# A change to a kernel

A Trainium2 kernel in raw Bass. Each change is traced through the code before it is run; then its result is given, and at the end why.

## The inputs

From the reference program:

~~~python
D_MODEL = 1024
BATCH = 1
SEQ = 512
DEPTH = 2
DEC_BATCH = 8
DEC_SEQ = 1
PAST_LEN = 4096
PAGE_SIZE = 128
D_MIX = 2 * D_MODEL
CONV_WIDTH = 4
CHUNK = 64
NORM_EPS = 1e-6
SSD_WIDTH = D_MIX // 2
SSD_HEAD_DIM = 64
SSD_HEADS = SSD_WIDTH // SSD_HEAD_DIM
SSD_GROUPS = 2
SSD_HPG = SSD_HEADS // SSD_GROUPS
SSD_STATE = 128
SSD_CONV_DIM = SSD_WIDTH + 2 * SSD_GROUPS * SSD_STATE
RET_WIDTH = D_MIX // 4
RET_HEADS = 4
RET_HEAD_DIM = RET_WIDTH // RET_HEADS
ROPE_BASE = 10000.0
LRU_WIDTH = D_MIX // 4
LRU_BLOCKS = 8
LRU_BLOCK_DIM = LRU_WIDTH // LRU_BLOCKS
LRU_C = 8.0
IN_WIDTH = SSD_WIDTH + SSD_CONV_DIM + SSD_HEADS + 4 * RET_WIDTH + 2 * LRU_WIDTH
PEER_KEYS = 128
PEER_EXPERTS = PEER_KEYS * PEER_KEYS
PEER_HEADS = 8
PEER_TOPK = 16
PEER_QUERY_DIM = 256
PEER_HALF = PEER_QUERY_DIM // 2
PEER_TOKEN_BLOCK = 256
kernel_name = 'hymba_ssd_retnet_rglru_peer_step'
~~~

The reference program's inputs, by name, type and shape:

~~~text
x_prompt: float32 [1, 512, 1024]
x_sample: float32 [8, 1, 1024]
state_ssd: float32 [2, 8, 16, 128, 64]
state_ssd_conv: float32 [2, 8, 3, 1536]
state_ret: float32 [2, 8, 4, 128, 128]
state_lru: float32 [2, 8, 512]
state_lru_conv: float32 [2, 8, 3, 512]
norm1_w: float32 [2, 1024]
w_in: float32 [2, 1024, 5648]
ssd_conv_w: float32 [2, 4, 1536]
ssd_conv_b: float32 [2, 1536]
ssd_dt_bias: float32 [2, 16]
ssd_a_log: float32 [2, 16]
ssd_d: float32 [2, 16]
ssd_norm_w: float32 [2, 1024]
lru_conv_w: float32 [2, 4, 512]
lru_conv_b: float32 [2, 512]
lru_wa: float32 [2, 8, 64, 64]
lru_ba: float32 [2, 512]
lru_wi: float32 [2, 8, 64, 64]
lru_bi: float32 [2, 512]
lru_lambda: float32 [2, 512]
w_out: float32 [2, 2048, 1024]
norm2_w: float32 [2, 1024]
peer_wq: float32 [2, 1024, 2048]
peer_keys: float32 [2, 8, 2, 128, 128]
peer_u: float32 [2, 16384, 1024]
peer_v: float32 [2, 16384, 1024]
final_norm_w: float32 [1024]
~~~

## The kernel

This version passes the check below. Parts that the changes do not touch are left out, as marked.

~~~python
from contextlib import ExitStack
import numpy as np
import concourse.bass as bass
from concourse import mybir
F32 = mybir.dt.float32
U32 = mybir.dt.uint32
ACT = mybir.ActivationFunctionType
ALU = mybir.AluOpType
AX = mybir.AxisListType
DEPTH, D, SEQ, NS = 2, 1024, 512, 8
T = SEQ + NS
HALF = T // 2
PAST = 4096
EPS = 1e-6
KT = D // 128
H_SSD, P_SSD, N_SSD = 16, 64, 128
H_RET, D_RET = 4, 128
KEYS, H_PEER, TOPK = 128, 8, 16
HC = 2 * H_PEER
SLOTS = H_PEER * TOPK
CH = 128
NCH = SEQ // CH
XBC, XR, KV, Q, Z, G, GATE = 0, 12, 16, 24, 28, 36, 40
NT = 44
Y_SSD, Y_RET, MIX = 16, 24, 28
UNITS = NT + 16 + 16
RING = 4
TILES_L = 1 + NT + 8 + 16
TT = T // 5
NBLK = T // TT
UBUF = 6
VBUF = 10
GRP = 2
NG = SLOTS // GRP
EXPERTS = KEYS * KEYS
ND = 4
STEPS = 73
EXP_AT = 76
ROWS_AT = 32
C_N1, C_N2, C_CW, C_CB, C_D, C_NW, C_BA, C_BI, C_LAM, NCOL = 0, 8, 16, 80, 96, 104, 112, 116, 120, 124
K_COS, K_SIN, K_PERM, K_ID, K_MASK, K_DM, K_GAM, K_TE, K_IOTA, K_ONE, K_FW, NCST = np.cumsum(
    [0, T, T, 128, 128, 128, 4 * CH, 4 * CH, 4, 128, 128, 8]).tolist()
CHEAD = 16
GAMMA_CH = [float((1.0 - 2.0 ** (-5 - h)) ** CH) for h in range(H_RET)]
GAMMA = [float(1.0 - 2.0 ** (-5 - h)) for h in range(H_RET)]
SCALE = D_RET ** -0.5
def decoder_step(nc, x, w, wdt, keys, u_tab, v_tab, cols, heads, cbuf, h0, wblk, s_ssd, s_ret, cst,
                 y, o_ssd_p, o_ret_p, o_tail, o_cbuf, o_lru, o_ssd_s, o_ret_s):
    with ExitStack() as ctx:
        def sb(name, shape):
            return ctx.enter_context(nc.sbuf_tensor(name, shape, F32))
        def sem(name):
            return ctx.enter_context(nc.semaphore(name))
# ... lines 54 to 56 left out
        C = sb("C", [128, NCST])
        mask = ctx.enter_context(nc.sbuf_tensor("mask", [128, 2, 128], mybir.dt.bfloat16))
# ... lines 59 to 68 left out
        c8 = sb("c8", [128, 6, 4])
        nA = sb("nA", [H_SSD, 1])
        PN = NT * T
        AN = PN + 11360
        AR = sb("AR", [128, AN])
        P = AR[:, 0:PN].rearrange("p (i t) -> p i t", t=T)
        top = [PN]
        def take(shape):
            n = int(np.prod(shape))
            ap = AR[:, top[0]:top[0] + n]
            top[0] += n
            assert top[0] <= AN, (top[0], AN)
            if len(shape) == 2:
                ap = ap.rearrange("p (a b) -> p a b", b=shape[1])
            if len(shape) == 3:
                ap = ap.rearrange("p (a b c) -> p a b c", b=shape[1], c=shape[2])
            return ap
# ... lines 86 to 98 left out
        S = take((H_SSD, P_SSD))
        Sr = take((H_RET, D_RET))
        top[0] = PN
# ... lines 102 to 106 left out
        top[0] = PN
        RW = H_SSD * P_SSD + H_SSD + H_RET * D_RET
# ... lines 109 to 111 left out
        sr_s_t = [take((H_RET, D_RET)) for _ in range(RING)]
        ab_s = take((H_SSD,))
        sdt = take((H_SSD,))
        rows_kept = take((4, T))
        R_CUM, R_NCUM, R_DT, R_TE = range(4)
        def row(i):
            return (rows_kept[0:H_SSD, i, :] if i < 4 else rows_tmp[0:H_SSD, i - 4, :])
        top[0] = PN + T
        rr, la, lt = (take((4, T)) for _ in range(3))
        top[0] = 0
# ... lines 122 to 132 left out
        pick = take((2, SLOTS))
# ... lines 134 to 140 left out
        dots = take((SLOTS,))
        act_d = take((SLOTS,))
        cf = take((SLOTS,))
        u_buf = [take((D,)) for _ in range(UBUF)]
        v_buf = [take((D,)) for _ in range(VBUF - RING)]
        v_buf += [ring[:, i, :, :].rearrange("p b c -> p (b c)") for i in range(RING)]
        PS = ctx.enter_context(nc.psum_tensor("PS", [128, 8, 512], F32))
        ident, ones = C[:, K_ID:K_ID + 128], C[:, K_ONE:K_ONE + 128]
        iota = C[:, K_IOTA:K_IOTA + 128]
        def halves(bank):
            return PS[:, bank:bank + 2, 0:HALF]
        def two(ap):
            return ap.rearrange("p (h t) -> p h t", h=2)
        def hs(i):
            return slice(i * HALF, (i + 1) * HALF)
# ... lines 156 to 160 left out
        raw, dt_raw = sem("raw"), sem("dt_raw")
        conv, act_x, mixin = sem("conv"), sem("act_x"), sem("mixin")
        rot_p, rot_x = sem("rot_p"), sem("rot_x")
# ... lines 164 to 168 left out
        ck_seg, ck_exp, ck_m = sem("ck_seg"), sem("ck_exp"), sem("ck_m")
        ck_y, ck_yr, ck_ye = sem("ck_y"), sem("ck_yr"), sem("ck_ye")
        ck_st, ck_S, st_p = sem("ck_st"), sem("ck_S"), sem("st_p")
        s_t, s_tk = sem("s_t"), sem("s_tk")
        s_rm, s_bc, s_new = sem("s_rm"), sem("s_bc"), sem("s_new")
        s_y, s_ye = sem("s_y"), sem("s_ye")
        ld_s, st_s = ([sem(f"{n}_s{i}") for i in range(RING)] for n in ("ld", "st"))
# ... lines 176 to 179 left out
        states_out, small_out = sem("states_out"), sem("small_out")
# ... lines 181 to 184 left out
        ld_ur = [sem(f"ld_ur{i}") for i in range(UBUF)]
        ld_vr = [sem(f"ld_vr{i}") for i in range(VBUF)]
        e_dot, e_act, e_cf, e_dg, e_mm = (sem(f"e_{n}") for n in ("dot", "act", "cf", "dg", "mm"))
        y_cp, y_tp, m_acc = sem("y_cp"), sem("y_tp"), sem("m_acc")
        st_y = sem("st_y")
        passed = sem("passed")
        v_seq, a_seq = sem("v_seq"), sem("a_seq")
        def apart(eng):
            eng.sem_inc(passed, 1)
        class Order:
            def __init__(self, eng, s):
                self.eng, self.s, self.n, self.settled = eng, s, 0, 0
            def restart(self):
                assert self.settled == self.n
                apart(self.eng)
                self.eng.sem_clear(self.s)
                self.n = self.settled = 0
            def mark(self, ins):
                ins.then_inc(self.s, 1)
                self.n += 1
            def settle(self):
                self.eng.wait_ge(self.s, self.n)
                self.settled = self.n
            def then(self, ins):
                self.mark(ins)
                self.settle()
        block = ctx.enter_context(nc.Block())
        @block.sync
        def _(sp):
            sp.dma_start(xT[:, :, :], x).then_inc(ld_x, 16)
            sp.dma_start(C[:, :], cst).then_inc(ld_x, 16)
            for s, n in ((w_free, RING), (pj_free, 2)):
                sp.sem_inc(s, n)
            for s in (small_out, states_out, ck_seg, ck_S, ck_ye, ck_st, ck_m, s_new, s_ye, s_bc, act_x, rot_x, *st_s):
                sp.sem_inc(s, 1)
            for l in range(DEPTH):
                def load_unit(g, s):
                    sp.dma_start(ring[:, s, :, :], w[l, g * RING + s]).then_inc(ld_w[s], 16)
                G_IN, G_OUT, freed, tiles = NT // RING, 4, (NT + 16) * l, l * TILES_L + NT + 1
                if l > 0:
                    sp.wait_ge(e_mm, l * NBLK * SLOTS)
                with sp.Fori(0, G_IN) as g:
                    for s in range(RING):
                        sp.wait_ge(w_free, freed + g * RING + s + 1)
                        load_unit(g, s)
                for g in range(G_OUT + 1):
                    for s in range(RING):
                        if g == 0:
                            sp.wait_ge(w_free, freed + NT + s + 1)
                        elif g % 2:
                            sp.wait_ge(w_half, l * KT + (g // 2) * RING + s + 1)
                        else:
                            sp.wait_ge(pj, tiles + (g // 2 - 1) * RING + s + 1)
                        load_unit(G_IN + g, s)
                with sp.Fori(1, 4) as g:
                    for s in range(RING):
                        sp.wait_ge(w_free, freed + NT + g * RING + s + 1)
                        load_unit(g + G_IN + G_OUT, s)
            sp.wait_ge(n_h, KT * (2 * DEPTH + 1))
            sp.dma_start(y, hT[:, :, :]).then_inc(st_y, 16)
            sp.wait_ge(st_y, 16)
        @block.gpsimd
        def _(pool):
            for l in range(DEPTH):
# ... lines 249 to 251 left out
                for dst, src in ((col[:, :], cols[l]), (head[:, :], heads[l]), (cb[:, :, :, :], cbuf[l]),
                                 (lru0[:, :, :], h0[l]), (blk[:, :, :], wblk[l]), (wd[:, :, :], wdt[l])):
                    pool.dma_start(dst, src).then_inc(ld_small, 16)
                pool.wait_ge(act_x, 16 * l + 16 + 1)
                pool.wait_ge(rot_x, 8 * l + 8 + 1)
                pool.wait_ge(dt_r, l + 1)
                apart(pool)
                with pool.Fori(0, NS // RING) as i:
                    for b in range(RING):
                        pool.wait_ge(st_s[b], 32 * (l * (NS // RING) + i) + 1)
                        apart(pool)
                        pool.dma_start(st_s_t[b], s_ssd[l, i * RING + b]).then_inc(ld_s[b], 16)
                        pool.dma_start(sr_s_t[b], s_ret[l, i * RING + b]).then_inc(ld_s[b], 16)
                pool.wait_ge(ck_0, l + 1)
                apart(pool)
                with pool.Fori(0, NCH) as c:
                    pool.wait_ge(ck_seg, 4 * (l * NCH + c) + 1)
                    rows = hT[0:H_SSD, 0:4, 0:SEQ].rearrange("p i (c j) -> p i c j", j=CH)
                    pool.tensor_copy(crow[0:H_SSD, :, :], rows[:, :, c, :]).then_inc(ck_r, 1)
                pool.wait_ge(ck_S, 7 * NCH * (l + 1) + 1)
                apart(pool)
                pool.dma_start(o_ssd_p[l], S.rearrange("p a b -> p (a b)")).then_inc(st_p, 16)
# ... lines 274 to 283 left out
                pool.dma_start(o_lru[l], lruo[:, :, :]).then_inc(st_small, 16)
                pool.wait_ge(x_mid, KT * l + KT)
                apart(pool)
                pool.dma_start(kT, keys[l]).then_inc(ld_keys, 16)
                pool.wait_ge(st_small, 48 * l + 48)
                pool.sem_inc(small_out, 1)
                for t in range(NBLK):
                    n = l * NBLK + t
                    pool.wait_ge(q_idx, n + 1)
                    for s in range(SLOTS):
                        g = n * SLOTS + s
                        row_at = bass.IndirectOffsetOnAxis(idx[t % 2][0:TT, s:s + 1], 0)
                        if g >= UBUF:
                            pool.wait_ge(e_dot, g - UBUF + 1)
                        pool.indirect_dma_start(u_buf[g % UBUF][0:TT], None, u_tab, row_at).then_inc(ld_ur[g % UBUF], 16)
                        if g >= VBUF:
                            pool.wait_ge(e_mm, g - VBUF + 1)
                        if s < RING:
                            pool.wait_ge(w_free, (l + 1) * (NT + 16) + RING)
                        pool.indirect_dma_start(v_buf[g % VBUF][0:TT], None, v_tab, row_at).then_inc(ld_vr[g % VBUF], 16)
            pool.wait_ge(st_p, 32 * DEPTH)
            pool.wait_ge(st_small, 48 * DEPTH)
        @block.tensor
        def _(pe):
            mm = pe.matmul
            def sums(src, bank, done, base):
                for k in range(KT):
                    pe.wait_ge(done, base + k + 1)
                    for h in range(2):
                        last = mm(PS[:, bank + h, 0:HALF], ones, src[:, k, hs(h)], start=(k == 0), stop=(k == KT - 1))
                return last
            def unit(l, g, s, b, k0, k1, src, first=True, final=True, normed=None):
                pe.wait_ge(ld_w[s], (l * (UNITS // RING) + g) * 16 + 16)
                for h in range(2):
                    for k in range(8):
                        if normed is not None and h == 0:
                            pe.wait_ge(n_h, normed + k + 1)
                        last = mm(PS[:, 2 * b + h, 0:HALF], ring[:, s, k, :], src[:, k0 + k, hs(h)],
                                  start=(first and k == 0), stop=(final and k == 7), skip_group_check=True)
                return last
            pe.wait_ge(ld_x, 32)
            for l in range(DEPTH):
                tile0 = l * TILES_L
                sums(hT, 0, n_sq, 2 * l * KT).then_inc(n_ss, 1)
                pe.wait_ge(ld_small, 96 * l + 96)
                pe.wait_ge(pj_free, tile0 + 1)
                for h in range(2):
                    for k in range(KT):
                        if h == 0:
                            pe.wait_ge(n_h, 2 * l * KT + k + 1)
                        last = mm(PS[0:H_SSD, 6 + h, 0:HALF], wd[:, k, :], hT[:, k, hs(h)], start=(k == 0), stop=(k == KT - 1))
                last.then_inc(pj, 1)
                def project(g, s):
                    pe.wait_ge(pj_free, tile0 + g * RING + s + 2)
                    unit(l, g, s, s % 2, 0, 8, hT).then_inc(pj, 1)
                with pe.Fori(0, 7) as g:
                    for s in range(RING):
                        project(g, s)
                for i in range(4):
                    project(7, i)
                    pe.wait_ge(raw, 28 * l + 28)
                    for j, t0 in enumerate((KV, Q)):
                        pe.wait_ge(rot_x, l * 8 + i * 2 + 1)
                        for h in range(2):
                            last = mm(PS[:, 4 + 2 * j + h, 0:HALF], C[:, K_PERM:K_PERM + 128],
                                      P[:, t0 + i, hs(h)], start=True, stop=True)
                        last.then_inc(rot_p, 1)
                pe.wait_ge(act_x, 16 * l + 16 + 1)
                pe.wait_ge(rot_x, 8 * l + 8 + 1)
                pe.wait_ge(dt_r, l + 1)
                for i in range(8):
# ... lines 355 to 427 left out
                    def outputs(q):
                        pe.wait_ge(ck_m, 12 * it + 3 * q + 3 + 1)
                        if q == 0:
                            pe.wait_ge(ck_tok, 4 * it + 3)
                        for r in range(4):
                            h = 4 * q + r
                            p0 = 64 * (h % 2)
                            o = PS[p0:p0 + 64, h // 8, (h // 2 % 4) * CH:(h // 2 % 4 + 1) * CH]
                            mm(o, vdt[:, h, :], dec[:, q % 2, r, :], start=True, stop=False, skip_group_check=True)
                            last = mm(o, S[:, h, :], ec[:, q % 2, r, :], start=False, stop=True, skip_group_check=True)
                        last.then_inc(ck_y, 1)
# ... lines 439 to 492 left out
                def scores(t):
                    n = l * NBLK + t
                    pe.wait_ge(q_sc, n)
                    for j in range(HC):
                        last = mm(PS[0:TT, 4 + j // 4, (j % 4) * KEYS:(j % 4 + 1) * KEYS], qT[:, j, t * TT:(t + 1) * TT], kT[:, j, :],
                                  start=True, stop=True)
                    last.then_inc(q_s, 1)
                def token_rows(t):
                    n = l * NBLK + t
                    if n > 0:
                        pe.wait_ge(x_cp, n)
                    if n > 1:
                        pe.wait_ge(m_acc, 2 * (n - 1))
                    for k in range(KT):
                        last = pe.transpose(PS[0:TT, 2 + k // 4, (k % 4) * 128:(k % 4 + 1) * 128], hT[:, k, t * TT:(t + 1) * TT], ident)
                    last.then_inc(x_tp, 1)
                def feature_rows(t):
                    n = l * NBLK + t
                    pe.wait_ge(y_cp, n + 1)
                    if t < NBLK - 1:
                        pe.wait_ge(x_cp, n + 2)
                    for k in range(KT):
                        last = pe.transpose(PS[:, 2 + k // 4, (k % 4) * TT:(k % 4 + 1) * TT], y_tok[0:TT, k * 128:(k + 1) * 128], C[0:TT, K_ID:K_ID + TT])
                    last.then_inc(y_tp, 1)
# ... lines 517 to 539 left out
        def _(act):
            A = act.activation
            own = Order(act, a_seq)
            def norm(m, ready, base, step):
                for k in range(KT):
                    if base + k * step > 0:
                        act.wait_ge(ready, base + k * step)
                    A(hT[:, k, :], xT[:, k, :], ACT.Square).then_inc(n_sq, 1)
                act.wait_ge(n_ss, m + 1)
                A(two(rs), halves(0), ACT.Sqrt, bias=eps[:, 0:1], scale=1.0 / D).then_inc(n_rt, 1)
            act.wait_ge(ld_x, 32)
            act.wait_ge(dt_q, 1)
            for l in range(DEPTH):
# ... lines 553 to 555 left out
                act.wait_ge(pj, tile0 + 1)
                A(two(dtr[0:H_SSD, :]), PS[0:H_SSD, 6:8, 0:HALF], ACT.Copy).then_inc(dt_raw, 1)
                def take_tile(g, s, func, done):
                    act.wait_ge(pj, tile0 + g * RING + s + 2)
                    own.then(A(two(P[:, g * RING + s, :]), halves(2 * (s % 2)), func))
                    act.sem_inc(pj_free, 1)
                    act.sem_inc(w_free, 1)
                    act.sem_inc(done, 1)
                def activate(g, s, func):
                    act.wait_ge(conv, 16 * l + g * RING + s + 1)
                    A(P[:, g * RING + s, :], cv[:, s % 2, :], func).then_inc(act_x, 1)
                def group_loop(a, b, func, done, post=None, post_func=None):
                    with act.Fori(a, b) as g:
                        own.restart()
                        for s in range(RING):
                            take_tile(g, s, func, done)
                            if post is not None:
                                activate(g - post, s, post_func)
                act.sem_inc(pj_free, 1)
                group_loop(0, 1, ACT.Copy, raw)
# ... lines 576 to 580 left out
                act.wait_ge(dt_q, 2 * l + 3)
                A(row(R_TE)[:, 0:SEQ], row(R_TE)[:, 0:SEQ], ACT.Exp).then_inc(dt_e, 1)
                A(row(R_CUM)[:, SEQ:T], row(4)[:, SEQ:T], ACT.Exp).then_inc(dt_e, 1)
                group_loop(2, 5, ACT.Copy, raw, 2, ACT.Silu)
                group_loop(5, 6, ACT.Copy, raw, 2, ACT.Copy)
                group_loop(6, 7, ACT.Copy, raw)
                group_loop(7, 8, ACT.Silu, mixin)
                with act.Fori(0, NS // RING) as i:
                    own.restart()
                    for s in range(RING):
                        n = l * NS + i * RING + s
                        take_tile(i + 8, s, ACT.Silu, mixin)
                        act.wait_ge(s_y, n + 1)
                        A(P[:, Y_SSD:Y_SSD + 12, bass.ds(i * RING + s + SEQ, 1)], PS[:, 7, H_SSD:H_SSD + 12].unsqueeze(2), ACT.Copy).then_inc(s_ye, 1)
                        act.dma_start(o_ssd_s[l, i * RING + s], st_s_t[s].rearrange("p a b -> p (a b)")).then_inc(st_s[s], 16)
                        act.dma_start(o_ret_s[l, i * RING + s], sr_s_t[s].rearrange("p a b -> p (a b)")).then_inc(st_s[s], 16)
                group_loop(10, 11, ACT.Gelu, mixin)
                act.wait_ge(act_x, 16 * l + 16 + 1)
                apart(act)
                act.wait_ge(rot_x, 8 * l + 8 + 1)
                apart(act)
                with act.Fori(0, NCH) as c:
# ... lines 603 to 668 left out
                def take_scores(t):
                    n = l * NBLK + t
                    act.wait_ge(q_s, n + 1)
                    A(s_sb[0:TT, :, :].rearrange("p a b -> p (a b)"), PS[0:TT, 4:8, :].rearrange("p a b -> p (a b)"), ACT.Copy).then_inc(q_sc, 1)
                def take_tokens(t):
                    n = l * NBLK + t
                    act.wait_ge(x_tp, n + 1)
                    A(hx[t % 2][0:TT, :], PS[0:TT, 2:4, :].rearrange("p a b -> p (a b)"), ACT.Copy).then_inc(x_cp, 1)
                def take_results(t):
                    n = l * NBLK + t
                    act.wait_ge(e_mm, (n + 1) * SLOTS)
                    A(y_tok[0:TT, :], PS[0:TT, 0:2, :].rearrange("p a b -> p (a b)"), ACT.Copy).then_inc(y_cp, 1)
                def gate_exps(t):
                    n = l * NBLK + t
                    act.wait_ge(q_sm, n + 1)
                    A(gate[t % 2][0:TT, :], gate[t % 2][0:TT, :], ACT.Exp).then_inc(q_ex, 1)
                def gelus(t, i):
                    g = (l * NBLK + t) * NG + i
                    act.wait_ge(e_dot, (g + 1) * GRP)
                    A(act_d[0:TT, i * GRP:(i + 1) * GRP], dots[0:TT, i * GRP:(i + 1) * GRP], ACT.Gelu).then_inc(e_act, 1)
                def diagonals(t, i):
                    g = (l * NBLK + t) * NG + i
                    act.wait_ge(e_cf, g + 1)
                    for r in range(GRP):
                        s = i * GRP + r
                        if g * GRP + r >= ND:
                            act.wait_ge(e_mm, g * GRP + r - ND + 1)
                        A(dg[s % ND][0:TT, :], C[0:TT, K_ID:K_ID + TT], ACT.Copy, scale=cf[0:TT, s:s + 1]).then_inc(e_dg, 1)
                take_scores(0)
                take_tokens(0)
                gate_exps(0)
                for t in range(NBLK):
                    if t < NBLK - 1:
                        take_scores(t + 1)
                    if t > 0:
                        take_results(t - 1)
                    gelus(t, 0)
                    for i in range(1, NG):
                        if i == EXP_AT // GRP and t < NBLK - 1:
                            gate_exps(t + 1)
                        gelus(t, i)
                        diagonals(t, i - 1)
                        if i == ROWS_AT // GRP + 2 and t < NBLK - 1:
                            take_tokens(t + 1)
                    diagonals(t, NG - 1)
                take_results(NBLK - 1)
            norm(2 * DEPTH, m_acc, 2 * NBLK * DEPTH, 0)
            for b in range(RING):
                act.wait_ge(st_s[b], 32 * DEPTH * (NS // RING) + 1)
        @block.vector
        def _(dve):
            own = Order(dve, v_seq)
            ts, tt, stt = dve.tensor_scalar, dve.tensor_tensor, dve.scalar_tensor_tensor
            def norm(m, w_col):
                dve.wait_ge(n_rt, m + 1)
                own.then(dve.reciprocal(rs, rs))
                for k in range(KT):
                    stt(hT[:, k, :], xT[:, k, :], w_col[:, k:k + 1], rs, ALU.mult, ALU.mult).then_inc(n_h, 1)
            def log1p_of(e, s, w, acc):
                own.then(ts(s, e, 2.0, None, ALU.add))
                own.then(dve.reciprocal(s, s))
                own.then(tt(s, e, s, ALU.mult))
                own.then(tt(w, s, s, ALU.mult))
                own.then(ts(acc, w, 1.0 / 17, None, ALU.mult))
                for k in (15, 13, 11, 9, 7, 5, 3):
                    own.then(stt(acc, acc, 1.0 / k, w, ALU.add, ALU.mult))
                own.then(stt(acc, acc, 1.0, s, ALU.add, ALU.mult))
# ... lines 736 to 739 left out
            for l in range(DEPTH):
# ... lines 741 to 795 left out
                own.restart()
                dve.wait_ge(raw, 28 * l + 28)
                apart(dve)
                with dve.Fori(0, 4) as i:
                    own.restart()
                    for j, t0 in enumerate((KV, Q)):
                        X = P[:, t0 + i, :]
                        dve.wait_ge(rot_p, 8 * l + i * 2 + j + 1)
                        own.mark(tt(two(rt[:, j, :]), halves(4 + 2 * j), two(C[:, K_SIN:K_SIN + T]), ALU.mult))
                        own.then(tt(X, X, C[:, K_COS:K_COS + T], ALU.mult))
                        tt(X, X, rt[:, j, :], ALU.add).then_inc(rot_x, 1)
                own.restart()
                dve.wait_ge(s_t, l + 1)
                own.mark(dve.tensor_copy(sdt[0:NS, :], PS[0:NS, 7, 0:H_SSD]))
                own.mark(dve.tensor_copy(tk_s[0:NS, D:D + H_SSD], PS[0:NS, 7, H_SSD:2 * H_SSD]))
                own.then(ts(tk_s[0:NS, D + H_SSD:RW], PS[0:NS, 6, :], SCALE, None, ALU.mult))
                own.then(tt(tk_s[0:NS, 0:D].rearrange("p (h q) -> p h q", q=P_SSD), PS[0:NS, 4:6, :].rearrange("p b (h q) -> p (b h) q", q=P_SSD),
                            sdt[0:NS, :].unsqueeze(2).to_broadcast([NS, H_SSD, P_SSD]), ALU.mult))
                with dve.Fori(0, NS // RING) as i:
                    for b in range(RING):
# ... lines 816 to 818 left out
                        s, r = st_s_t[b], sr_s_t[b]
                        dve.wait_ge(s_bc, n + 1)
                        ts(rm_s[0:NS, :], tk_s[0:NS, :], C[0:NS, bass.ds(i * RING + b + K_ID, 1)], None, ALU.mult).then_inc(s_rm, 1)
                        dve.wait_ge(ld_s[b], 32 * (l * (NS // RING) + i + 1))
                        for h in range(H_RET):
                            own.mark(ts(r[:, h, :], r[:, h, :], GAMMA[h], None, ALU.mult))
                        dve.wait_ge(s_bc, n + 1 + 1)
                        own.then(dve.tensor_copy(ab_s, PS[:, 7, 0:H_SSD]))
                        own.then(tt(s, s, ab_s.unsqueeze(2).to_broadcast([128, H_SSD, P_SSD]), ALU.mult))
# ... lines 828 to 844 left out
                with dve.Fori(0, NCH) as c:
# ... lines 846 to 848 left out
                    X = PS[:, 0:2, :].rearrange("p b (h q) -> p (b h) q", q=P_SSD)
# ... lines 850 to 913 left out
                with dve.Fori(0, 2) as g:
                    own.restart()
                    for m in range(RING):
                        dve.wait_ge(pj, tile0 + NT + 1 + g * RING + m + 1)
                        X = two(xT[:, g * RING + m, :])
# ... lines 919 to 924 left out
                R = slice(0, TT)
                grid = [TT, H_PEER, TOPK, TOPK]
                pair = s_top[R].rearrange("p (h c) j -> p h c j", c=2)
                def top_part(vals, rows, out, ids, part):
                    half, what = (0, 0, 0, 1, 1)[part], ("max", "find", "drop", "max", "find")[part]
                    o = slice(8 * half, 8 * half + 8)
                    for i in rows:
                        if what == "max":
                            own.mark(dve.max(out[R, i, o], vals[R, i, :]))
                        elif what == "find":
                            own.mark(dve.max_index(ids[R, i, o], out[R, i, o], vals[R, i, :]))
                        else:
                            own.mark(dve.match_replace(vals[R, i, :], out[R, i, o], vals[R, i, :], -3.0e38))
                def select(side):
                    return i_f[R].rearrange("p (h c) j -> p h c j", c=2)[:, :, side, :].unsqueeze(2).to_broadcast(grid)
                def choose(t, step):
                    n = l * NBLK + t
                    own.settle()
                    if step == 0:
                        dve.wait_ge(q_sc, n + 1)
                    if step < 40:
                        top_part(s_sb, range(2 * (step % 8), 2 * (step % 8) + 2), s_top, i_u, step // 8)
                    elif step == 40:
                        own.mark(dve.tensor_copy(i_f[R], i_u[R]))
                        own.mark(tt(cand[R].rearrange("p h (a b) -> p h a b", b=TOPK), pair[:, :, 0, :].unsqueeze(3).to_broadcast(grid),
                                    pair[:, :, 1, :].unsqueeze(2).to_broadcast(grid), ALU.add))
                    elif step < 61:
                        i = (step - 41) % 4
                        top_part(cand, range(2 * i, 2 * i + 2), c_top, sel, (step - 41) // 4)
                    elif step == 61:
                        sel1 = sel[R].rearrange("p h k -> p (h k)")
                        own.mark(ts(j_u[R, 0, :], sel1, 4, None, ALU.logical_shift_right))
                        own.mark(ts(j_u[R, 1, :], sel1, 15, None, ALU.bitwise_and))
                        tt(gate[t % 2][R].rearrange("p (h k) -> p h k", k=TOPK), c_top[R],
                           c_top[R, :, 0:1].to_broadcast([TT, H_PEER, TOPK]), ALU.subtract).then_inc(q_sm, 1)
                    elif step == 62:
                        own.mark(dve.tensor_copy(j_f[R], j_u[R]))
                    elif step < 69:
                        side, what = (step - 63) // 3, (step - 63) % 3
                        oh4 = oh[R].rearrange("p (h k) j -> p h k j", k=TOPK)
                        if what == 0:
                            own.mark(tt(oh[R], C[R, K_IOTA:K_IOTA + TOPK].unsqueeze(1).to_broadcast([TT, SLOTS, TOPK]),
                                        j_f[R, side, :].unsqueeze(2).to_broadcast([TT, SLOTS, TOPK]), ALU.is_equal))
                        elif what == 1:
                            own.mark(tt(oh4, oh4, select(side), ALU.mult))
                        else:
                            own.mark(dve.tensor_reduce(pick[R, side, :].unsqueeze(2), oh[R], AX.X, ALU.add))
                    elif step == 69:
                        own.mark(ts(pick[R, 0, :], pick[R, 0, :], float(KEYS), float(l * EXPERTS), ALU.mult, ALU.add))
                    elif step == 70:
                        tt(idx[t % 2][R, :], pick[R, 0, :], pick[R, 1, :], ALU.add).then_inc(q_idx, 1)
                        dve.wait_ge(q_ex, n + 1)
                        own.mark(dve.tensor_reduce(gsum[R, 0, :].unsqueeze(2), gate[t % 2][R].rearrange("p (h k) -> p h k", k=TOPK), AX.X, ALU.add))
                    elif step == 71:
                        own.mark(dve.reciprocal(gsum[R, 1, :], gsum[R, 0, :]))
                    elif step == 72:
                        g3 = gate[t % 2][R].rearrange("p (h k) -> p h k", k=TOPK)
                        own.mark(tt(g3, g3, gsum[R, 1, :].unsqueeze(2).to_broadcast([TT, H_PEER, TOPK]), ALU.mult))
                def dot(t, s):
                    g = (l * NBLK + t) * SLOTS + s
                    dve.wait_ge(ld_ur[g % UBUF], 16 * (g // UBUF + 1))
                    u = u_buf[g % UBUF][R, :]
                    dve.tensor_tensor_reduce(u, u, hx[t % 2][R, :], 1.0, 0.0, ALU.mult, ALU.add, dots[R, s:s + 1]).then_inc(e_dot, 1)
                def coefficients(t, i):
                    g = (l * NBLK + t) * NG + i
                    dve.wait_ge(e_act, g + 1)
                    o = slice(i * GRP, (i + 1) * GRP)
                    tt(cf[R, o], act_d[R, o], gate[t % 2][R, o], ALU.mult).then_inc(e_cf, 1)
                def add_results(t):
                    n = l * NBLK + t
                    dve.wait_ge(y_tp, n + 1)
                    for i in range(2):
                        X = xT[:, 4 * i:4 * i + 4, t * TT:(t + 1) * TT]
                        tt(X, X, PS[:, 2 + i, 0:4 * TT].rearrange("p (k c) -> p k c", c=TT), ALU.add).then_inc(m_acc, 1)
                for step in range(STEPS):
                    choose(0, step)
                for t in range(NBLK):
                    own.settle()
                    dve.wait_ge(x_cp, l * NBLK + t + 1)
                    for i in range(NG):
                        for r in range(GRP):
                            dot(t, i * GRP + r)
                        if i > 0:
                            coefficients(t, i - 1)
                        if i == 4 and t > 0:
                            add_results(t - 1)
                        for step in range(max(i - 6, 0) * GRP, max(i - 5, 0) * GRP):
                            if t < NBLK - 1 and step < STEPS:
                                choose(t + 1, step)
                    coefficients(t, NG - 1)
                add_results(NBLK - 1)
                dve.wait_ge(m_acc, 2 * NBLK * (l + 1))
            own.restart()
            norm(2 * DEPTH, C[:, K_FW:K_FW + 8])
def kernel(**inputs):
# ... lines 1020 to 1022 left out
    def feat(a):
        return a.reshape(DEPTH, -1, 128).transpose(0, 2, 1)
    stream = np.concatenate([i["x_prompt"][0], i["x_sample"][:, 0]])
    ins = {"x": stream.reshape(T, KT, 128).transpose(2, 1, 0)}
# ... lines 1027 to 1033 left out
    ins["w"] = np.concatenate([units(w_main), out_units, units(i["peer_wq"])], axis=1)
    ins["wdt"] = cut(2560, 2576).reshape(DEPTH, 8, 128, 16).transpose(0, 2, 1, 3)
    ins["keys"] = i["peer_keys"].reshape(DEPTH, HC, KEYS, 128).transpose(0, 3, 1, 2)
    ins["u_tab"] = i["peer_u"].reshape(DEPTH * EXPERTS, D)
    ins["v_tab"] = i["peer_v"].reshape(DEPTH * EXPERTS, D)
    convw = np.concatenate([i["ssd_conv_w"], i["lru_conv_w"]], axis=2)
    convb = np.concatenate([i["ssd_conv_b"], i["lru_conv_b"]], axis=1)
    ins["cols"] = np.concatenate([
# ... lines 1042 to 1046 left out
    cbuf = np.concatenate([i["state_ssd_conv"], i["state_lru_conv"]], axis=3)
# ... lines 1048 to 1059 left out
    ang = np.tile((inv[:, None] * pos[None, :]).astype(np.float32), (2, 1)).astype(np.float64)
# ... lines 1061 to 1067 left out
    gam = np.tile(np.concatenate([np.exp((np.arange(CH) + 1) * g) for g in lg])[None], (128, 1))
    te = np.stack([np.exp((CH - 1 - np.arange(CH)) * g) * SCALE for g in lg], axis=1)
    cst = np.concatenate([np.cos(ang), np.sin(ang), perm, np.eye(128), mask, dm, gam, te,
                          np.tile(np.arange(128.0)[None], (128, 1)), np.ones((128, 128))], axis=1).astype(np.float32)
# ... lines 1072 to 1075 left out
    nc = _bacc.Bacc("TRN2", target_bir_lowering=False, num_devices=1)
    ins = {n: np.ascontiguousarray(a, dtype=np.float32) for n, a in ins.items()}
    args = {n: nc.dram_tensor(n, a.shape, F32, kind="ExternalInput").ap() for n, a in ins.items()}
    args |= {n: nc.dram_tensor(n, s, F32, kind="ExternalOutput").ap() for n, s in outs.items()}
    decoder_step(nc, **args)
    r = _run(nc, [ins], core_ids=[0]).results[0]
    y = r["y"].transpose(2, 1, 0).reshape(T, D)
# ... lines 1083 to 1093 left out
~~~

## The check

Each version is built for the chip and then run in the instruction-level simulator with its race detector on. The run must end, and the outputs must be finite and agree with the reference within bounds. A version can fail by a data race, a semaphore race, a deadlock, NaN or inf, wrong values, a read of memory that it has not written, or a refusal by the build. The simulator fills memory that was never written with NaN and refuses most reads of bytes that still belong to an earlier tile. The race detector takes semaphore waits and drains, with what follows from them, as order. Queue order serves between TensorE's matmuls and transposes, except in the row-tile case below; on another engine it does not order a compute instruction's write after an earlier compute instruction's read, whatever the distance. It also counts as data races, when nothing orders them, two engines on one PSUM bank and 32-partition quadrant, reads included; two matmuls from different row tiles of one tiling mode into one bank and quadrant; and two Pool instructions in which different Q7 cores both read or both write the same 16 partitions, the cores being counted from each operand's start partition. A wait on an engine's compute instruction covers its earlier compute instructions. Most reads of SBUF or PSUM bytes last written under another tensor's name are refused, padding included.

## Change 1, to the kernel above

~~~diff
--- before.py
+++ after.py
@@ -28,13 +28,16 @@
 TILES_L = 1 + NT + 8 + 16
 TT = T // 5
 NBLK = T // TT
+GRP, NG = 1, KEYS
+NB, BT, EARLY = 1, 1, 1
 UBUF = 6
 VBUF = 10
-GRP = 2
-NG = SLOTS // GRP
+SG = 2
+NSG = SLOTS // SG
 EXPERTS = KEYS * KEYS
 ND = 4
 STEPS = 73
+TURNS = (0, 4, 5, 0), (4, 7, 4, 80)
 EXP_AT = 76
 ROWS_AT = 32
 C_N1, C_N2, C_CW, C_CB, C_D, C_NW, C_BA, C_BI, C_LAM, NCOL = 0, 8, 16, 80, 96, 104, 112, 116, 120, 124
@@ -44,7 +47,7 @@
 GAMMA_CH = [float((1.0 - 2.0 ** (-5 - h)) ** CH) for h in range(H_RET)]
 GAMMA = [float(1.0 - 2.0 ** (-5 - h)) for h in range(H_RET)]
 SCALE = D_RET ** -0.5
-def decoder_step(nc, x, w, wdt, keys, u_tab, v_tab, cols, heads, cbuf, h0, wblk, s_ssd, s_ret, cst,
+def decoder_step(nc, x, w, wdt, keys, u_tab, v_tab, cols, heads, cbuf, h0, wblk, s_ssd, s_ret, cst, gates, early,
                  y, o_ssd_p, o_ret_p, o_tail, o_cbuf, o_lru, o_ssd_s, o_ret_s):
     with ExitStack() as ctx:
         def sb(name, shape):
@@ -69,7 +72,7 @@
         c8 = sb("c8", [128, 6, 4])
         nA = sb("nA", [H_SSD, 1])
         PN = NT * T
-        AN = PN + 11360
+        AN = PN + 11376
         AR = sb("AR", [128, AN])
         P = AR[:, 0:PN].rearrange("p (i t) -> p i t", t=T)
         top = [PN]
@@ -112,7 +115,15 @@
         sr_s_t = [take((H_RET, D_RET)) for _ in range(RING)]
         ab_s = take((H_SSD,))
         sdt = take((H_SSD,))
+        take((16,))
         rows_kept = take((4, T))
+        top[0] = PN + 10 * T
+        r_in = [take((KT, 128)) for _ in range(2)]
+        r_out = [take((D,)) for _ in range(2)]
+        assert top[0] <= PN + 9296
+        u_rows = nc.dram_tensor("u_rows", (DEPTH * EXPERTS, D), F32, kind="Internal").ap()
+        u_tiles = u_rows.rearrange("(n p) d -> n p d", p=128)
+        v_rows = v_tab.rearrange("l i p e d -> (l i p e) d")
         R_CUM, R_NCUM, R_DT, R_TE = range(4)
         def row(i):
             return (rows_kept[0:H_SSD, i, :] if i < 4 else rows_tmp[0:H_SSD, i - 4, :])
@@ -185,6 +196,8 @@
         ld_ur = [sem(f"ld_ur{i}") for i in range(UBUF)]
         ld_vr = [sem(f"ld_vr{i}") for i in range(VBUF)]
         e_dot, e_act, e_cf, e_dg, e_mm = (sem(f"e_{n}") for n in ("dot", "act", "cf", "dg", "mm"))
+        r_ld, r_st = ([sem(f"r_{n}{i}") for i in range(2)] for n in ("ld", "st"))
+        r_tp, r_cp = sem("r_tp"), sem("r_cp")
         y_cp, y_tp, m_acc = sem("y_cp"), sem("y_tp"), sem("m_acc")
         st_y = sem("st_y")
         passed = sem("passed")
@@ -215,7 +228,7 @@
             sp.dma_start(C[:, :], cst).then_inc(ld_x, 16)
             for s, n in ((w_free, RING), (pj_free, 2)):
                 sp.sem_inc(s, n)
-            for s in (small_out, states_out, ck_seg, ck_S, ck_ye, ck_st, ck_m, s_new, s_ye, s_bc, act_x, rot_x, *st_s):
+            for s in (*r_st, small_out, states_out, ck_seg, ck_S, ck_ye, ck_st, ck_m, s_new, s_ye, s_bc, act_x, rot_x, r_cp, r_cp, *st_s):
                 sp.sem_inc(s, 1)
             for l in range(DEPTH):
                 def load_unit(g, s):
@@ -252,6 +265,17 @@
                 for dst, src in ((col[:, :], cols[l]), (head[:, :], heads[l]), (cb[:, :, :, :], cbuf[l]),
                                  (lru0[:, :, :], h0[l]), (blk[:, :, :], wblk[l]), (wd[:, :, :], wdt[l])):
                     pool.dma_start(dst, src).then_inc(ld_small, 16)
+                def load_tile(i, b):
+                    pool.dma_start(r_in[b], u_tab[l, i]).then_inc(r_ld[b], 16)
+                for b in range(2):
+                    load_tile(b, b)
+                with pool.Fori(0, KEYS // 2 - 1) as i:
+                    for b in range(2):
+                        pool.wait_ge(r_tp, l * KEYS + i * 2 + b + 1)
+                        load_tile(i * 2 + b + 2, b)
+                for b in range(2):
+                    pool.wait_ge(r_st[b], 16 * (KEYS // 2) * (l + 1) + 1)
+                    apart(pool)
                 pool.wait_ge(act_x, 16 * l + 16 + 1)
                 pool.wait_ge(rot_x, 8 * l + 8 + 1)
                 pool.wait_ge(dt_r, l + 1)
@@ -295,12 +319,12 @@
                         row_at = bass.IndirectOffsetOnAxis(idx[t % 2][0:TT, s:s + 1], 0)
                         if g >= UBUF:
                             pool.wait_ge(e_dot, g - UBUF + 1)
-                        pool.indirect_dma_start(u_buf[g % UBUF][0:TT], None, u_tab, row_at).then_inc(ld_ur[g % UBUF], 16)
+                        pool.indirect_dma_start(u_buf[g % UBUF][0:TT], None, u_rows, row_at).then_inc(ld_ur[g % UBUF], 16)
                         if g >= VBUF:
                             pool.wait_ge(e_mm, g - VBUF + 1)
                         if s < RING:
                             pool.wait_ge(w_free, (l + 1) * (NT + 16) + RING)
-                        pool.indirect_dma_start(v_buf[g % VBUF][0:TT], None, v_tab, row_at).then_inc(ld_vr[g % VBUF], 16)
+                        pool.indirect_dma_start(v_buf[g % VBUF][0:TT], None, v_rows, row_at).then_inc(ld_vr[g % VBUF], 16)
             pool.wait_ge(st_p, 32 * DEPTH)
             pool.wait_ge(st_small, 48 * DEPTH)
         @block.tensor
@@ -336,9 +360,21 @@
                 def project(g, s):
                     pe.wait_ge(pj_free, tile0 + g * RING + s + 2)
                     unit(l, g, s, s % 2, 0, 8, hT).then_inc(pj, 1)
-                with pe.Fori(0, 7) as g:
-                    for s in range(RING):
-                        project(g, s)
+                def turn(i, b):
+                    n = l * KEYS + i
+                    pe.wait_ge(r_ld[b], 16 * (l * (KEYS // 2) + 1) + (i - b) * 8)
+                    pe.wait_ge(r_cp, n + 1)
+                    for k in range(KT):
+                        last = pe.transpose(PS[:, 4 + 2 * b + k // 4, (k % 4) * 128:(k % 4 + 1) * 128], r_in[b][:, k, :], ident)
+                    last.then_inc(r_tp, 1)
+                pe.wait_ge(dt_raw, l + 1)
+                for a, z, per, first in TURNS:
+                    with pe.Fori(a, z) as g:
+                        for s in range(RING):
+                            project(g, s)
+                            for r in range(per):
+                                turn((g - a) * (RING * per) + (first + s * per + r), (s * per + r) % 2)
+                pe.wait_ge(r_cp, KEYS * (l + 1) + 2)
                 for i in range(4):
                     project(7, i)
                     pe.wait_ge(raw, 28 * l + 28)
@@ -564,11 +600,22 @@
                 def activate(g, s, func):
                     act.wait_ge(conv, 16 * l + g * RING + s + 1)
                     A(P[:, g * RING + s, :], cv[:, s % 2, :], func).then_inc(act_x, 1)
+                def take_turned(i, b):
+                    n = l * KEYS + i
+                    act.wait_ge(r_tp, n + 1)
+                    act.wait_ge(r_st[b], 16 * l * (KEYS // 2) + (i - b) * 8 + 1)
+                    A(r_out[b], PS[:, 4 + 2 * b:6 + 2 * b, :].rearrange("p a b -> p (a b)"), ACT.Copy).then_inc(r_cp, 1)
+                    act.wait_ge(r_cp, n + 1 + 2)
+                    act.dma_start(u_tiles[n], r_out[b]).then_inc(r_st[b], 16)
                 def group_loop(a, b, func, done, post=None, post_func=None):
                     with act.Fori(a, b) as g:
                         own.restart()
                         for s in range(RING):
                             take_tile(g, s, func, done)
+                            if b <= 7:
+                                first, per = (0, 5) if b <= 4 else (80 - 64, 4)
+                                for r in range(per):
+                                    take_turned(g * (RING * per) + (first + s * per + r), (s * per + r) % 2)
                             if post is not None:
                                 activate(g - post, s, post_func)
                 act.sem_inc(pj_free, 1)
@@ -581,7 +628,8 @@
                 act.wait_ge(dt_q, 2 * l + 3)
                 A(row(R_TE)[:, 0:SEQ], row(R_TE)[:, 0:SEQ], ACT.Exp).then_inc(dt_e, 1)
                 A(row(R_CUM)[:, SEQ:T], row(4)[:, SEQ:T], ACT.Exp).then_inc(dt_e, 1)
-                group_loop(2, 5, ACT.Copy, raw, 2, ACT.Silu)
+                group_loop(2, 4, ACT.Copy, raw, 2, ACT.Silu)
+                group_loop(4, 5, ACT.Copy, raw, 2, ACT.Silu)
                 group_loop(5, 6, ACT.Copy, raw, 2, ACT.Copy)
                 group_loop(6, 7, ACT.Copy, raw)
                 group_loop(7, 8, ACT.Silu, mixin)
@@ -683,16 +731,16 @@
                     act.wait_ge(q_sm, n + 1)
                     A(gate[t % 2][0:TT, :], gate[t % 2][0:TT, :], ACT.Exp).then_inc(q_ex, 1)
                 def gelus(t, i):
-                    g = (l * NBLK + t) * NG + i
-                    act.wait_ge(e_dot, (g + 1) * GRP)
-                    A(act_d[0:TT, i * GRP:(i + 1) * GRP], dots[0:TT, i * GRP:(i + 1) * GRP], ACT.Gelu).then_inc(e_act, 1)
+                    g = (l * NBLK + t) * NSG + i
+                    act.wait_ge(e_dot, (g + 1) * SG)
+                    A(act_d[0:TT, i * SG:(i + 1) * SG], dots[0:TT, i * SG:(i + 1) * SG], ACT.Gelu).then_inc(e_act, 1)
                 def diagonals(t, i):
-                    g = (l * NBLK + t) * NG + i
+                    g = (l * NBLK + t) * NSG + i
                     act.wait_ge(e_cf, g + 1)
-                    for r in range(GRP):
-                        s = i * GRP + r
-                        if g * GRP + r >= ND:
-                            act.wait_ge(e_mm, g * GRP + r - ND + 1)
+                    for r in range(SG):
+                        s = i * SG + r
+                        if g * SG + r >= ND:
+                            act.wait_ge(e_mm, g * SG + r - ND + 1)
                         A(dg[s % ND][0:TT, :], C[0:TT, K_ID:K_ID + TT], ACT.Copy, scale=cf[0:TT, s:s + 1]).then_inc(e_dg, 1)
                 take_scores(0)
                 take_tokens(0)
@@ -703,14 +751,14 @@
                     if t > 0:
                         take_results(t - 1)
                     gelus(t, 0)
-                    for i in range(1, NG):
-                        if i == EXP_AT // GRP and t < NBLK - 1:
+                    for i in range(1, NSG):
+                        if i == EXP_AT // SG and t < NBLK - 1:
                             gate_exps(t + 1)
                         gelus(t, i)
                         diagonals(t, i - 1)
-                        if i == ROWS_AT // GRP + 2 and t < NBLK - 1:
+                        if i == ROWS_AT // SG + 2 and t < NBLK - 1:
                             take_tokens(t + 1)
-                    diagonals(t, NG - 1)
+                    diagonals(t, NSG - 1)
                 take_results(NBLK - 1)
             norm(2 * DEPTH, m_acc, 2 * NBLK * DEPTH, 0)
             for b in range(RING):
@@ -986,9 +1034,9 @@
                     u = u_buf[g % UBUF][R, :]
                     dve.tensor_tensor_reduce(u, u, hx[t % 2][R, :], 1.0, 0.0, ALU.mult, ALU.add, dots[R, s:s + 1]).then_inc(e_dot, 1)
                 def coefficients(t, i):
-                    g = (l * NBLK + t) * NG + i
+                    g = (l * NBLK + t) * NSG + i
                     dve.wait_ge(e_act, g + 1)
-                    o = slice(i * GRP, (i + 1) * GRP)
+                    o = slice(i * SG, (i + 1) * SG)
                     tt(cf[R, o], act_d[R, o], gate[t % 2][R, o], ALU.mult).then_inc(e_cf, 1)
                 def add_results(t):
                     n = l * NBLK + t
@@ -1001,17 +1049,17 @@
                 for t in range(NBLK):
                     own.settle()
                     dve.wait_ge(x_cp, l * NBLK + t + 1)
-                    for i in range(NG):
-                        for r in range(GRP):
-                            dot(t, i * GRP + r)
+                    for i in range(NSG):
+                        for r in range(SG):
+                            dot(t, i * SG + r)
                         if i > 0:
                             coefficients(t, i - 1)
                         if i == 4 and t > 0:
                             add_results(t - 1)
-                        for step in range(max(i - 6, 0) * GRP, max(i - 5, 0) * GRP):
+                        for step in range(max(i - 6, 0) * SG, max(i - 5, 0) * SG):
                             if t < NBLK - 1 and step < STEPS:
                                 choose(t + 1, step)
-                    coefficients(t, NG - 1)
+                    coefficients(t, NSG - 1)
                 add_results(NBLK - 1)
                 dve.wait_ge(m_acc, 2 * NBLK * (l + 1))
             own.restart()
@@ -1034,8 +1082,8 @@
     ins["w"] = np.concatenate([units(w_main), out_units, units(i["peer_wq"])], axis=1)
     ins["wdt"] = cut(2560, 2576).reshape(DEPTH, 8, 128, 16).transpose(0, 2, 1, 3)
     ins["keys"] = i["peer_keys"].reshape(DEPTH, HC, KEYS, 128).transpose(0, 3, 1, 2)
-    ins["u_tab"] = i["peer_u"].reshape(DEPTH * EXPERTS, D)
-    ins["v_tab"] = i["peer_v"].reshape(DEPTH * EXPERTS, D)
+    ins["u_tab"] = i["peer_u"].reshape(DEPTH, NG, GRP * 128, 8, 128).transpose(0, 1, 4, 3, 2)
+    ins["v_tab"] = i["peer_v"].reshape(DEPTH, NG, GRP, 128, D).transpose(0, 1, 3, 2, 4)
     convw = np.concatenate([i["ssd_conv_w"], i["lru_conv_w"]], axis=2)
     convb = np.concatenate([i["ssd_conv_b"], i["lru_conv_b"]], axis=1)
     ins["cols"] = np.concatenate([
@@ -1076,6 +1124,8 @@
     nc = _bacc.Bacc("TRN2", target_bir_lowering=False, num_devices=1)
     ins = {n: np.ascontiguousarray(a, dtype=np.float32) for n, a in ins.items()}
     args = {n: nc.dram_tensor(n, a.shape, F32, kind="ExternalInput").ap() for n, a in ins.items()}
+    args["gates"] = nc.dram_tensor("gates", (NB, 128, KEYS * BT), F32, kind="Internal").ap()
+    args["early"] = nc.dram_tensor("early", (EARLY, 128, GRP * T), F32, kind="Internal").ap()
     args |= {n: nc.dram_tensor(n, s, F32, kind="ExternalOutput").ap() for n, s in outs.items()}
     decoder_step(nc, **args)
     r = _run(nc, [ins], core_ids=[0]).results[0]
~~~

### Trace

1. Diff inventory.
 - Constants: `GRP, NG` become 1 and 128. The old slot grouping becomes `SG = 2` and `NSG = 64`. `TURNS`, `NB`, `BT` and `EARLY` are added.
 - Signature and arguments: `gates` and `early`, Internal DRAM.
 - `AN` grows by 16. `take((16,))` moves `rows_kept`. `r_in` and `r_out` alias AR. `u_rows`, `u_tiles` and `v_rows` are DRAM views.
 - Semaphores: `r_ld`, `r_st`, `r_tp`, `r_cp`. SP seeds each `r_st` with 1 and `r_cp` with 2.
 - Pool: tile loads, `r_st` waits, and gathers from `u_rows` and `v_rows`.
 - PE: `turn` on banks 4 to 7, interleaved with projections, with waits on `dt_raw` and `r_cp`.
 - ACT: `take_turned` inside `group_loop`; the loop (2,5) is split.
 - Slot loops on ACT and DVE: renames to `SG` and `NSG`.
 - Host: new layouts of `u_tab` and `v_tab`.

2. Layout of the tables. `u_tab` is `[l, i, d_inner, k, e]`, so `u_tab[l, i]` is [128, 8, 128] and matches `take((KT, 128))`. Transposing `r_in[b][:, k, :]` puts expert e on partition e and columns k*128 + d_inner in bank 4+2b+k//4. `r_out` row e is then the D values in order. `u_tiles[l*128+i]` is rows l*16384 + i*128 + e, the index that step 69 builds with `float(l * EXPERTS)`. For `v_tab`, the e dim is 1, so `(l i p e)` gives the same row number. Both tables keep their meaning.

3. Do the turns cover 0..127 on both engines in one order? On PE, g=0, s=0 gives 0..4 and g=3, s=3 gives 60+15..19 = 75..79. The second entry at g=4, s=0 gives 80..83, and g=6, s=3 gives 32+80+12..15 = 124..127. On ACT, b<=4 gives g*20+s*5+r. For b of 5, 6 or 7 it gives g*16+16+s*4+r, which is 80 at g=4 and 127 at the end. The split at 4 is needed for this and is made. The parities agree with i%2, since 20, 16 and 80 are even. Group 1's call is in left-out lines; its b must be 2, giving per=5.

4. Is PSUM double buffering sound? `r_cp` starts at 2, and turn n waits for n+1, so n-1 copies are done and copy n-2 of the same bank pair is complete. Turn 0 needs 1; turn 2 needs 3, which is copy 0; turn 127 needs 128, which is copies 0..125. In layer 1, n=128 needs 129, so 127 copies, through copy 126. ACT reads pair b after `r_tp` reaches n+1. PE may meanwhile write the other pair, in different banks.

5. Other users of banks 4 to 7. Projections use banks 2*(s%2)+h, that is 0..3. The dt product sits in 6 and 7, and ACT's read of it increments `dt_raw`; the new `pe.wait_ge(dt_raw, l + 1)` stands before the first turn. The rotations write banks 4 to 7 after `pe.wait_ge(r_cp, KEYS * (l + 1) + 2)`, so all copies are over. Layer 0's score reads precede layer 1's dt copy on ACT, and that copy's completion covers them. No collision is left here.

6. Could the seeds on `r_cp` and ACT's increments be confused? Turn 1 waits for 2, which a seed or copy 0 might reach. SP does its `sem_inc`s before its weight loads, and turn 0 follows `project(0, 0)`, which waits on `ld_w[0]`. Both seeds precede any copy. The same chain covers the seeds of `r_st`.

7. `r_ld` thresholds. Tile i=2j+b needs 16*(64l+j+1), and the formula gives 16*(64l+1)+16j. Pool's loop runs i=0..62, loading tiles 2..127. Load 2 waits `r_tp` >= 1; load 127 waits l*128+126, meaning turn 125 is done. Each turn has itself waited for the previous load of its slot, so one DMA per semaphore is in flight. Layer 1 resumes at 1024+16.

8. `r_out` and its stores. ACT waits `r_st[b]` >= 16*(64l+j)+1, so the previous store of this slot has landed. After the copy it waits `r_cp` >= n+3, equal to seed 2 plus n+1 copies, so the DMA reads finished bytes. For n=0 that is 3; for n=127 it is 130. ACT's own queue order is not relied upon.

9. Does the interleaving block? PE does `project(g,s)` and then its turns; ACT does `take_tile(g,s)`, the same turns, then `activate`. Turn n needs only copy n-2, and ACT's copy n needs turn n. Pool's loads need only `r_tp`, and the small loads that PE wants were issued before them. Pool's `r_st` waits end at 16*64*(l+1)+1, exactly 64 stores per slot plus the seed. After `project(7,i)`, PE waits for copies that ACT makes in group 6 without needing group 7. No cycle appears.

10. SBUF overlap. `r_in` occupies PN+5200..7248 and `r_out` 7248..9296. The assert compares 9296 with 9296. With `RW` = 1552 and two such row buffers in the partly unseen lines, the tail is 3104+4096+2048+32+16 = 9296, so `rows_kept` begins there and ends at 11376, the new `AN`. `lt`, at 4680..6760, overlaps `r_in`, but the gate work belongs after the complete `act_x` wait on PE, past all turns; its exact consumers are unseen. The sample-state tiles overlap both, and Pool waits for both final `r_st` values before loading them. Those counts follow turns 126 and 127 through the copies, so the reads of `r_in` are covered too. `rows_tmp`, used by the decays work, lies in left-out lines; the 10*T base is not contradicted by anything printed.

11. Layer 1 reuse. The expert phase's buffers run into this region. `r_out` is first written after ACT's norm has waited for all of layer 0's `m_acc`. The new Pool loads into `r_in` come at layer start, behind left-out Pool lines. The printed gather waits alone leave the last few `u_buf` and `v_buf` readers open (`g - UBUF + 1`, `g - VBUF + 1`). Whether the left-out lines wait for the layer's end is not shown; this is a residual risk, not a finding.

12. DRAM order. Layer 0's gathers follow Pool's waits for all 64 stores on each `r_st`, so the written rows have landed. Layer 1's stores write the upper half; even treated as overlapping layer 0's gathers, they follow through `ld_ur`, the dots, `m_acc` and ACT's norm. Gathers in layer l address only rows of layer l.

13. Operand rules. PE reads SBUF and writes fp32 PSUM with 128 columns per transpose. ACT reads two adjacent banks into SBUF. Pool and ACT DMAs touch only SBUF and DRAM, never PSUM, in line with the Trainium skill's "PSUM — Partial Sum Buffer". Dynamic DRAM indices already occur on both queues.

14. Renames. `gelus`, `diagonals`, `coefficients` and the DVE loop all move together: `e_dot` at (g+1)*2, `e_act` at g+1, 64 groups. `EXP_AT // SG` = 38 and `ROWS_AT // SG + 2` = 18 are as before. A hidden use of `GRP` in PE's slot loop cannot be checked. `gates` and `early` are never accessed by the printed lines, and the keyword call supplies both.

15. Weighing. No printed line yields a fault. The riskiest new access is the Pool load of `r_in`. Within a layer it is closed by `pool.wait_ge(r_tp, l * KEYS + i * 2 + b + 1)`; across layers it rests on unseen waits, where a data race would be the first failure. The forecast is a pass.

Verdict before the run: it passes the check (chance of passing: 80 in 100).

### Result

The version failed with a data race.

~~~text
RaceCondition: Single-core race (core 0)
WRITE(AR) without proper synchronization with prior op READ(AR) that updates r_st1 to 1025, but this WRITE only waited on r_st1 >= 1009. The prior op is SDMA packets on HWDGE queue of Activation (qActDynamicHW) engines 0,1,2,3,4,5,6,7,8,9,10,11,12,13,14,15 (#127 on engine 0).
Prior Instruction I-21165 : ACT DMACopy wait:S[r_cp]>=130 out=[dt.float32@u_rows_set+16646144:[[1024, 128], [1, 1024]]] in=[dt.float32@AR_set+31152:[[34256, 128], [1, 1024]]] queue=qActDynamicHW mode=Copy oob_is_err=True cce_op=AluOpType.bypass single_packet=False ant_dge_precooked=True  update:S[r_st1]+=16
Current Instruction I-28311 : DVE TensorCopy wait:S[s_t]>=1 out=[dt.float32@AR_set+32144:[[34256, 8], [1, 16]]] in=[dt.float32@PS_set+3584:[[4096, 8], [1, 16]]]  update:S[v_seq]++1
~~~

## Trying a fix

The prior op is ACT's last store, `act.dma_start(u_tiles[n], r_out[b])` for turn 127. It reads 1024 columns from 31152, that is PN+8272, so `r_out[1]` ends at PN+9296. It raises `r_st1` to 1025. The current op is DVE's first copy into `sdt`, 16 columns at 32144, or PN+9264. Change 1 placed `r_out` over it. Pool waits for 1025, but only before the sample-state loads. DVE's `sdt` copy comes before its `ld_s` waits and waits on `s_t`; 1009 is only the store before. The copy needs the last store's completion in each layer. Moving `r_out` down would disturb the `10 * T` base, whose neighbours are unseen, so DVE waits instead. `ab_s` also lies there, but follows `ld_s` and hence Pool's waits.

~~~diff
--- before.py
+++ after.py
@@ -854,4 +854,5 @@
                         tt(X, X, rt[:, j, :], ALU.add).then_inc(rot_x, 1)
                 own.restart()
+                dve.wait_ge(r_st[1], 16 * (KEYS // 2) * (l + 1) + 1)
                 dve.wait_ge(s_t, l + 1)
                 own.mark(dve.tensor_copy(sdt[0:NS, :], PS[0:NS, 7, 0:H_SSD]))
~~~

The new wait asks for 1025 in layer 0 and 2049 in layer 1, the seed plus every store of slot 1, so `sdt` is written after the last read. ACT issues those stores by group 6 without needing this later DVE work, so no cycle arises. Layer 1's stores follow ACT's own wait for 1025, so the count cannot race. The main risk is Pool's layer 1 load into `r_in` over expert buffers, which rests on left-out waits. Chance of passing: 74 in 100.

The patched version passed the check.

The run confirms that the added wait orders the `sdt` copy after the last `r_out[1]` store in both layers; the patched version was not run on a chip. It cures the fault. It gives up the overlap of DVE's sample copies with slot 1's last store and keeps the whole change. The forecast's worry about the layer 1 load into `r_in` rested on left-out waits, and the run reported no race there.

## Why change 1 failed

The deciding rule is the one that the Trainium skill gives under "DMA: Bandwidth & Descriptors": only the full completion count shows that a transfer is over. The copy that fills the row, counted by `r_cp`, says nothing of the store that reads it afterwards.

In the kernel before the change the same `sdt` write had no `r_out` store beneath it, so it needed no such wait.

A chip could be harmed too: if the DVE copy came first, `sdt` values would go into rows of `u_rows`. The intervening work makes that unlikely in time, but nothing orders it (not run).

The trace in hindsight. Step 10 is where the trace went wrong. It summed the tail to 9296 correctly, with the 16-column takes in it, and then closed the overlap with "The sample-state tiles overlap both, and Pool waits for both final `r_st` values before loading them." That protects what Pool loads. It was assumed to protect everything in the overlap.

By the same sum, `ab_s` is at 9248 and `sdt` at 9264, counted from `PN`. The first is safe behind the `ld_s` waits. The printed `own.mark(dve.tensor_copy(sdt[0:NS, :], PS[0:NS, 7, 0:H_SSD]))`, which stands before that layer's first printed `ld_s` wait, would have shown the other case.

Step 8 gave the needed numbers for earlier stores but never asked who waits for the last one besides Pool. Step 9 also puts PE's wait for the copies "After `project(7,i)`"; the diff has `pe.wait_ge(r_cp, KEYS * (l + 1) + 2)` before the loop that calls `project(7, i)`. That slip makes no cycle, since ACT makes those copies by group 6. Step 15's "No printed line yields a fault" is therefore false. Step 11's cross-layer worry was not what failed, and the patched version passed with no wait added there.

To carry over. When new DMA staging buffers are laid over existing scratch, list every later writer in the range, small tiles included, and check that each is ordered after every DMA that reads it, as by a wait for its full completion count; a wait by one engine covers another engine's write only where that write is ordered after the wait, and a wait on the copy that filled the buffer does not show that the DMA has read it.
